# A change to a kernel

A Trainium2 kernel in raw Bass. Each change is traced through the code before it is run; then its result is given, and at the end why.

## The inputs

From the reference program:

~~~python
D_MODEL = 2048
BATCH = 1
SEQ = 256
DEPTH = 1
N_META = 16
CONV_W = D_MODEL // 2
N_CONV_GROUPS = 16
CONV_K = 3
RWKV_W = D_MODEL // 2
HEAD_N = 64
N_RWKV_HEADS = RWKV_W // HEAD_N
DECAY_LORA = 96
AAA_LORA = 96
GATE_LORA = 256
D_FF = 5632
FFN_K = 3
RMS_EPS = 1e-6
GN_EPS = 64e-5
DECAY_SCALE = math.exp(-0.5)
CONV_COLS = 3 * CONV_W
RWKV_COLS = 3 * RWKV_W + DECAY_LORA + AAA_LORA + GATE_LORA
IN_COLS = CONV_COLS + RWKV_COLS
N_MIXERS = 4
HEAD_DIM = 64
N_HEADS = D_MODEL // HEAD_DIM
N_KV_HEADS = N_HEADS // 4
GQA_GROUP = N_HEADS // N_KV_HEADS
WINDOW = 128
Q_BLOCK = 128
DIFF_HEADS = D_MODEL // (2 * HEAD_DIM)
DIFF_V_DIM = 2 * HEAD_DIM
HGRN_HEAD_DIM = 128
HGRN_HEADS = D_MODEL // HGRN_HEAD_DIM
HGRN_CHUNK = 64
IDX_HEADS = 16
IDX_DIM = 64
TOPK_MAX = 256
CONV_WIDTH = 3
NUM_BUCKETS = 32
MAX_DISTANCE = 128
N_SWA = len(range(0, DEPTH, N_MIXERS))
N_DIFF = len(range(1, DEPTH, N_MIXERS))
N_HGRN = len(range(2, DEPTH, N_MIXERS))
SWA_IN = sum(SWA_SPLITS)
def setup_inputs(seed=0):
    out = dict(first_inputs(seed))
    for name, value in second_inputs(seed + 1).items():
        if name != "x":
            out[name + "_2"] = value
    return out
def setup_inputs(seed=0):
    import zlib
    import numpy as np
    out = dict(_drawn_inputs(seed))
    spreads = {}
    factors = {'w_decay_up': 8.0, 'k_k': 7.489, 'ln_x_b': 3.223, 'swa_sinks_2': 5.346}
    for name, (base, spread) in spreads.items():
        noise = np.random.default_rng([zlib.crc32(name.encode()), seed]).standard_normal(out[name].shape)
        drawn = base * np.exp(spread * noise) if base else spread * noise
        out[name] = __import__('jax').numpy.asarray(drawn.astype(out[name].dtype))
    for name, factor in factors.items():
        out[name] = (out[name] * factor).astype(out[name].dtype)
    return out
~~~

## The kernel

This version passes the check below. Parts that the changes do not touch are left out, as marked.

~~~python
import math
from contextlib import ExitStack
import numpy as np
import concourse.bass as bass
from concourse import mybir
F32 = mybir.dt.float32
F32R = mybir.dt.float32r
ALU = mybir.AluOpType
ACT = mybir.ActivationFunctionType
P = 128
D = 2048
KT = D // P
# ... lines 13 to 18 left out
RT = RW // P
HEAD = 64
# ... lines 21 to 44 left out
                  ("a0", RT), ("k_k", RT), ("k_a", RT), ("r_k", RT), ("ln_w", RT), ("ln_b", RT),
                  ("conv_w", 3 * RT), ("conv_ffn", 3 * FT), ("conv_ffn2", 6 * FT)]:
    VEC[_name] = _n
    _n += _w
N_VEC = _n
C = 64
CHUNK_LENGTHS = [64, 64, 64, 64, 16]
# ... lines 52 to 58 stand in the diff
        SLOT[_c, _name] = len(SLOT)
# ... lines 60 to 66 stand in the diff
FILL, USED, ENDED = {}, {}, {}
_n = 0
for (_c, _name), _s in SLOT.items():
    _k = HALVES_OF[_c].get(_name, 0)
    FILL[_s] = range(_n, _n + _k)
    USED[_s] = [FIRST_FILL + x // 2 for x in range(_n, _n + _k) if x % 2]
    for _x in range(_n, _n + _k):
# ... lines 74 to 102 left out
def program(nc, d):
    with ExitStack() as ctx:
        def sem(name):
            return ctx.enter_context(nc.semaphore(name))
# ... lines 107 to 112 left out
        def persistent(name, shape, dt=F32):
            t = at(name, shape, dt, base[0])
            size = 4 * int(np.prod(shape[1:]))
# ... lines 116 to 138 left out
        def region(name, shape, offset, dt=F32):
            return at(name, shape, dt, R + offset)
# ... lines 141 to 147 left out
        ycl = region("ycl", [P, RT, LG], 91072, F32R)
        cum = region("cum", [P, RT, L], 99328)
        pe1 = region("pe1", [P, RT, C + 1], 108032)
        pinv = region("pinv", [P, RT, C], 110112)
        fac = [region("fac0", [P, RT, 2, C], 112160), region("fac1", [P, RT, 2, C], 116256)]
        bk = region("bk", [P, RT, 2, C], 120352)
        lmask = region("lmask", [P, 6, C], 124448)
# ... lines 155 to 161 stand in the diff
        sw = region("sw", [P, RT, L], 136128)
        reset = region("reset", [P, L], 144832)
        zd = region("zd", [P, 4, L], 147904)
        wdu = region("wdu", [LORA, RW], 152256)
        aup = region("aup", [LORA, RW], 156352)
        table = region("table", [32, N_HEADS], 82816)
        onehot = region("onehot", [32, 384], 160448)
# ... lines 169 to 171 left out
        def chunk_buffer(name):
            t = region(name, [P, RT, C], _o[0])
            _o[0] += 4 * RT * C
# ... lines 175 to 183 left out
        tt = at("tt", [P, RT, C], F32, LENT)
        tn = at("tn", [P, RT, C], F32, LENT + 4 * RT * C)
        qb = at("qb", [P, RT, C], F32, LENT + 8 * RT * C)
        zb = at("zb", [P, RT, C], F32, LENT + 12 * RT * C)
        st = region("st", [P, RT, C], 52224)
# ... lines 189 to 192 left out
        ysq = [region("ysq", [P, RT, C], 95200)] * 3 + [kt, bt]
# ... lines 194 to 221 left out
        for name, shape in (("sinks", [P, N_HEADS]), ("nsinks", [P, N_HEADS]), ("negmax", [P, 2, 2, 2]),
                            ("rowsum", [P, 2, 2, 2]), ("rdenom", [P, 2, 2, 2])):
            small.append(at(name, shape, F32, _o[0]))
            _o[0] += 4 * int(np.prod(shape[1:]))
        sinks, nsinks, negmax, rowsum, rdenom = small
        mix2 = region("mix2", [P, KT, SEQ], 52224)
        ps = ctx.enter_context(nc.psum_tensor("ps", [P, 8, 512], F32))
# ... lines 229 to 262 left out
        kt_ready, vb_ready, bt_ready, tn_ready, tt_ready = (sem("kt_ready"), sem("vb_ready"), sem("bt_ready"),
                                                            sem("tn_ready"), sem("tt_ready"))
        am_ready, q_done, q_ready, dn_done, dt_done = (sem("am_ready"), sem("q_done"), sem("q_ready"), sem("dn_done"),
                                                       sem("dt_done"))
        z_done, zb_ready, u_done, u_ready, s_done, st_ready, y_done, y_ready = (
            sem("z_done"), sem("zb_ready"), sem("u_done"), sem("u_ready"), sem("s_done"), sem("st_ready"),
# ... lines 269 to 276 stand in the diff
        nsinks_ready, sink_ready, s_ready, sc_ready, p_ready, sum_ready, pn_ready = (
            sem("nsinks_ready"), sem("sink_ready"), sem("s_ready"), sem("sc_ready"), sem("p_ready"), sem("sum_ready"),
            sem("pn_ready"))
        p_turned, pt_ready, o_done, o_high, o_low = (sem("p_turned"), sem("pt_ready"), sem("o_done"),
                                                     sem("o_high"), sem("o_low"))
        G0, n = {}, 0
# ... lines 283 to 294 left out
        OUTPUTS = ("w_out", "down", "out2")
# ... lines 296 to 314 left out
            return [(b, m * b, m) for b in range(parts)]
        root_column, inverse_column = root[:, 0:3], root[:, 4:7]
        XSPLIT = {"w_in": 0, "gate_up": 1, "in2": 2, "up2": 3}
        PAIRS = D_FF // 512
        OUT_PARTS = [(0, 0, 1024), (0, 1024, D), (1, 0, 1024), (1, 1024, 1536), (1, 1536, D)]
        N_RC = len(CHUNK_LENGTHS)
        T0 = [sum(CHUNK_LENGTHS[:c]) for c in range(N_RC)]
        LAST = N_RC - 1
        Z_BANK = [7] * LAST + [5]
        TA = T0[LAST - 1]
        TILE_HALF = [slice(0, 4), slice(4, 8)]
        def level(c, l):
            return sum(LEVELS[:c]) + l + 1
        def inner(c, l):
            return sum(LEVELS[:c]) - c + l
        def turned_level(c, l):
            return sum(LEVELS[:c]) - c + l + 1
        def not_last(c, l):
            return sum(LEVELS[:c]) - 2 * c + l
        def bank(b):
            return ps[:, b, :].rearrange("p (f t) -> p f t", f=RT)
        def halves(b):
            return ps[:, b:b + 2, 0:4 * C].rearrange("p b (f t) -> p b f t", f=4)
        def by_half(tiles):
            return tiles.rearrange("p (b f) t -> p b f t", b=2)
        def grams(b):
            return ps[:, b:b + 2, :].rearrange("p b (f x t) -> p (b f) x t", f=4, x=2)
        HEAD_ROWS = [slice(0, HEAD), slice(HEAD, P)]
        block = ctx.enter_context(nc.Block())
        @block.sync
        def _(sp):
            def tiles_in(j):
                sp.dma_start(h[:, 2 * j:2 * j + 2, :], d["ht"][:, 2 * j:2 * j + 2, :]).then_inc(h_landed[j], 16)
            constants = [(ones, "ones", consts), (table, "table", consts), (onehot, "onehot", consts),
                         (maskrow, "maskrow", consts), (ident, "ident", consts), (bones, "bones", consts),
                         (aup, "aup", lora_landed), (wdu, "wdu", lora_landed), (reset, "reset", lora_landed),
                         (lmask, "lmask", lora_landed), (gmask, "gmask", lora_landed), (identc, "identc", lora_landed),
                         (center, "center", lora_landed)]
# ... lines 353 to 389 left out
        def _(pool):
# ... lines 391 to 397 left out
            for s, (name, n) in enumerate(SUMS):
# ... lines 399 to 423 left out
                for c, m in enumerate(CHUNK_LENGTHS):
                    t0 = T0[c]
# ... lines 426 to 430 left out
                    if m < C:
# ... lines 432 to 439 left out
        def _(act):
            def high(n, slot):
# ... lines 442 to 448 left out
                act.activation(wh[:, slot], raw[:, slot], ACT.Copy).then_inc(high_ready, 1)
# ... lines 450 to 456 left out
            def square(src, index, n):
                if index >= 2:
                    act.wait_ge(sq_added, index - 1)
                act.activation(sq[:, index % 2, 0:n], src, ACT.Square).then_inc(sq_ready, 1)
            def take_root(name):
                act.wait_ge(ss_done, SUM[name] + 1)
                if name in OUTPUTS:
                    n = TOKENS[name]
                    b, _, m = token_parts(name)[-1]
                    act.activation(root_column[0:m, 0:b + 1], ps[0:m, 0:b + 1, 0], ACT.Sqrt, scale=1.0 / D,
# ... lines 467 to 469 left out
                    act.activation(rstd_post[:, 0:n], ps[:, 2, 0:n], ACT.Copy).then_inc(rstd_ready, 1)
                    return
                for b, col, t, n in sum_parts(name):
                    last = act.activation(root[:, t:t + n], ps[:, b, col:col + n], ACT.Sqrt, scale=1.0 / D, bias=eps[:, 0:1])
                last.then_inc(root_ready, 1)
            def x_tile(name, k, t0, gain):
                n = TOKENS[name]
                act.activation(x_halves(name)[0][:, k, 0:n], h[:, k, t0:t0 + n], ACT.Copy, scale=vcol(gain, k)).then_inc(x_high, 1)
                if FIRST[name]:
                    square(h[:, k, t0:t0 + n], SQ0[name] + k, n)
            def opening(name, tile):
                first = FIRST[name]
                for c in range(8):
# ... lines 483 to 485 left out
                    if c == 0 and first == 0:
                        act.wait_ge(half_landed, 16)
                        act.activation(wh[:, 0, 0], raw[:, 0, 0], ACT.Copy).then_inc(half_high, 1)
# ... lines 489 to 495 left out
                    if c == 0:
                        act.wait_ge(landed[0], 16)
                        act.activation(wh[:, 0, 1], raw[:, 0, 1], ACT.Copy).then_inc(high_ready, 1)
# ... lines 499 to 514 left out
            def mix_group(name, g, src, n):
                if g == 3:
                    x = OUTPUTS.index(name)
                    for k in range(4):
# ... lines 519 to 524 left out
                        else:
                            act.activation(sq_last[:, k - 2, 0:n], ps[:, 4 + k, 0:n], ACT.Square).then_inc(last_sq, 1)
                    return
                if name in WIDE:
                    b = 4 * (g % 2)
                    act.wait_ge(chunk_used, FIRST[name] + (g + 1) * CHUNKS[name])
                    act.activation(second[:], ps[:, b:b + 4, SEQ:2 * SEQ], ACT.Copy).then_inc(second_ready, 1)
# ... lines 532 to 535 left out
                for k in range(4 * g, 4 * g + 4):
                    act.activation(src[:, k, :], src[:, k, :], ACT.Copy, scale=vcol(POST_GAIN[name], k)).then_inc(gained, 1)
            def kept(name):
                return min(FIRST[name] + 4 * CHUNKS[name] + RING - 1, N_CHUNKS)
            def plain(name, evacuate, skipped=0, stops={}, ahead=0, late=0):
                first, per = FIRST[name], CHUNKS[name]
                for g in range(skipped, GROUPS[name]):
# ... lines 543 to 548 left out
                    if name in OUTPUTS and g == GROUPS[name] - 1:
                        count = min(count, per - 1)
                        act.activation(warmed[:, 2 + OUTPUTS.index(name):3 + OUTPUTS.index(name)], eps[:], ACT.Sqrt)
                    head = min(count, 1)
                    highs(start, head, start % RING)
                    if g and g - 1 not in stops:
                        evacuate(g - 1)
                    if count - head > 8:
                        more(start + head, count - head)
                    else:
                        highs(start + head, count - head, (start + head) % RING)
# ... lines 560 to 571 left out
            act.activation(warmed[:, 1:2], eps[:], ACT.Sqrt)
# ... lines 573 to 594 left out
            def lengths(half):
                act.wait_ge(pre_pe, 5 + half)
                act.activation(rkr[:, TILE_HALF[half]], ps[:, 4:8, 0:L], ACT.Sqrt).then_inc(pre_act, 1)
# ... lines 598 to 607 left out
            act.activation(rkr[:], kn[:], ACT.Square).then_inc(pre_act, 1)
# ... lines 609 to 614 left out
            def decays(c):
                n, t0 = CHUNK_LENGTHS[c], T0[c]
# ... lines 617 to 619 left out
                act.activation(pe1[:, :, 1:n + 1], cum[:, :, t0:t0 + n], ACT.Exp, scale=-DECAY_SCALE).then_inc(exp_ready, 1)
                act.activation(pinv[:, :, 0:n], cum[:, :, t0:t0 + n], ACT.Exp, scale=DECAY_SCALE).then_inc(exp_ready, 1)
# ... lines 622 to 624 left out
            highs(52, 8)
            def conv_high(half):
                act.wait_ge(yv_ready, half + 1)
                act.activation(ych[:, TILE_HALF[half]], bg[:], ACT.Copy).then_inc(y_high, 1)
            def refill(s):
                if ENDED.get(s - 2) == 9:
                    conv_high(0)
# ... lines 632 to 641 stand in the diff
                act.activation(ysq[c][:, :, 0:n], bank(7)[:, :, 0:n], ACT.Sqrt, scale=1.0 / HEAD,
                               bias=gn_eps[:, 0:1]).then_inc(yroot_ready, 1)
            def gates(half):
                act.wait_ge(bk_ready, 2 * N_RC)
                for f in range(4 * half, 4 * half + 4):
                    act.wait_ge(gate_done, f + 1)
                    act.activation(gate[:, f], ps[:, f % 4, 0:LG], ACT.Copy)
                    act.activation(gatew[:, f], ps[:, f % 4, 0:LG], ACT.Copy, scale=vcol("ln_w", f)).then_inc(gate_read, 1)
                    if f == 5:
                        conv_high(1)
            for c in range(N_RC):
                n, t0 = CHUNK_LENGTHS[c], T0[c]
                refill(SLOT[c, "gram"])
                act.wait_ge(vb_turned, c + 1)
                act.activation(vb[:], bank(4), ACT.Copy).then_inc(vb_ready, 1)
                if c < LAST:
                    act.wait_ge(b_turned, c + 1)
                    act.activation(bt[:], bank(5), ACT.Copy).then_inc(bt_ready, 1)
                refill(SLOT[c, "turn"])
                for l in range(1, LEVELS[c]):
                    act.wait_ge(q_done, inner(c, l))
                    act.activation(qb[:], bank(4), ACT.Copy).then_inc(q_ready, 1)
                    if l == 1 and c < LAST:
                        decays(c + 1)
                    if l == 2 and c < LAST:
                        act.wait_ge(k_turned, c + 1)
                        act.activation(kt[:], bank(5), ACT.Copy).then_inc(kt_ready, 1)
                    if l == 2 and c:
                        squares_of_y(c - 1)
# ... lines 671 to 674 left out
                        gates(1)
                    refill(SLOT[c, f"P{l}"])
                    if l == LEVELS[c] - 1:
                        act.wait_ge(z_done, c + 1)
                        act.activation(zb[:], bank(Z_BANK[c]), ACT.Copy).then_inc(zb_ready, 1)
                    refill(SLOT[c, f"J{l}"])
                act.wait_ge(u_done, c + 1)
# ... lines 682 to 687 stand in the diff
                    act.wait_ge(taps_done, 2)
# ... lines 689 to 696 stand in the diff
            act.activation(yrh[:, :, TA - TG:LG], yg[:, :, TA - TG:LG], ACT.Copy).then_inc(y_high, 1)
            act.dma_start(h[:], d["ht"]).then_inc(h_again, 16)
            plain("w_out", lambda g: mix_group("w_out", g, mix, LG), ahead=4, late=4)
            take_root("w_out")
            def residual_tile(name, k, t0, gain, base):
                act.wait_ge(h_ready, base + k + 1)
                x_tile(name, k, t0, gain)
            def feed_forward(name, block2):
# ... lines 705 to 711 left out
                def activated(p):
                    act.wait_ge(av_ready, p + P0 + 1)
                    act.activation(acth[:, bass.ds(p * 4, 4), :], av[:], ACT.Copy).then_inc(act_high, 1)
                def low_halves(p, half):
# ... lines 716 to 718 left out
                    act.activation(ups[half][:], ps[:, 4 * half:4 * half + 4, SEQ:2 * SEQ], ACT.Copy).then_inc(ups_ready, 1)
# ... lines 720 to 757 left out
            act.activation(vt[:, 0], ps[:, 4, :], ACT.Copy, scale=rstd_rows[:, 0:1])
            act.activation(vt[:, 1], ps[:, 5, :], ACT.Copy, scale=rstd_rows[:, 1:2]).then_inc(group_read, 1)
            highs(FIRST["in2"] + 22, 3, 2)
            highs(FIRST["in2"] + 25, 3, 1)
            def softmax_pair(i):
# ... lines 763 to 768 left out
                for e in range(2):
                    for b, cols in enumerate((slice(0, QB + 1), slice(QB + 1, SINKW))):
                        last = act.activation(pr[:, s, e, cols], sc[:, s, e, cols], ACT.Exp, scale=-1.0,
# ... lines 772 to 775 left out
            def turn_out(i):
# ... lines 777 to 779 left out
                act.activation(pt[:, i % 2].rearrange("p t q -> p (t q)"),
                               ps[:, 6:8, :].rearrange("p b n -> p (b n)")[:, 0:6 * QB], ACT.Copy).then_inc(pt_ready, 1)
            def out_high(i):
                act.wait_ge(o_done, i + 1)
                act.activation(y2h[:, i], ps[:, 7, SEQ:2 * SEQ], ACT.Copy).then_inc(o_high, 1)
# ... lines 785 to 804 left out
            def rows_of_h(t):
                act.wait_ge(h_turned, t + 1)
                act.activation(ht[:, t], ps[:, 4:8, :].rearrange("p b n -> p (b n)"), ACT.Copy).then_inc(ht_ready, 1)
            def square_rows(g, t):
                if g + t:
                    act.wait_ge(squared, 2 * g + t)
                act.activation(spent[:], ps[:, 2 * g + t, :], ACT.Square, accum_out=squares[:, t, g:g + 1]).then_inc(squared, 1)
            def squares_of_rows(g):
                if g < 3:
# ... lines 814 to 816 left out
                    if g == 2:
                        act.activation(warmed[:, 5:6], eps[:], ACT.Sqrt)
                    return
                act.wait_ge(partial_ready, 1)
                for t in range(2):
# ... lines 822 to 827 left out
                    act.activation(spread[:, t:t + 1], squares[:, t, 3:4], ACT.Sqrt, scale=1.0 / D,
# ... lines 829 to 834 left out
        def _(dve):
# ... lines 836 to 890 left out
            def plain(name, evacuate, skipped=0, stops={}, middles={}, ahead=0, late=0):
                first, per = FIRST[name], CHUNKS[name]
                for g in range(skipped, GROUPS[name]):
# ... lines 894 to 901 left out
                    head = min(count, 1)
                    lows(start, head, start % RING)
                    if g and g - 1 not in stops:
                        evacuate(g - 1)
                    if count - head > 8:
                        more(start + head, count - head)
                    elif g in middles:
                        lows(start + head, 3, (start + head) % RING)
                        middles[g]()
                        lows(start + head + 3, count - head - 3, (start + head + 3) % RING)
                    else:
                        lows(start + head, count - head, (start + head) % RING)
# ... lines 914 to 954 left out
            def keys():
                dve.wait_ge(z_ready, 3)
                for f in range(RT):
                    last = dve.tensor_scalar(kn[:, f], z[:, 4 + f, 1:L + 1], vcol("k_k", f), None, ALU.mult)
# ... lines 959 to 976 left out
            def inverse_lengths(c, half):
                n, t0 = CHUNK_LENGTHS[c], T0[c]
                part = rkr[:, TILE_HALF[half], t0:t0 + n]
                dve.wait_ge(pre_act, 9)
                dve.tensor_scalar(part, part, 1e-12, None, ALU.max).then_inc(dve_step, 1)
                dve.wait_ge(dve_step, steps.add())
                dve.reciprocal(part, part).then_inc(dve_step, 1)
                steps.add()
            def unit_keys(c):
                n, t0 = CHUNK_LENGTHS[c], T0[c]
                dve.wait_ge(dve_step, steps.n)
                dve.scalar_tensor_tensor(kn[:, :, t0:t0 + n], kn[:, :, t0:t0 + n], -1.0, rkr[:, :, t0:t0 + n], ALU.mult,
                                         ALU.mult).then_inc(dve_step, 1)
                dve.wait_ge(dve_step, steps.add())
                dve.scalar_tensor_tensor(b_[:, :, t0:t0 + n], kn[:, :, t0:t0 + n], -1.0, b_[:, :, t0:t0 + n], ALU.mult,
                                         ALU.mult).then_inc(keys_ready, 1)
            def factors(c):
                n, t0 = CHUNK_LENGTHS[c], T0[c]
# ... lines 995 to 997 left out
                if n < C:
                    dve.memset(dst[:, :, :, n:C], 0.0)
                dve.tensor_copy(pend[:, c], pe1[:, :, n])
                dve.tensor_tensor(dst[:, :, 0, 0:n], kn[:, :, t0:t0 + n], pe1[:, :, 0:n], ALU.mult)
# ... lines 1002 to 1034 left out
            inverse_lengths(0, 0)
            lows(46, 1, 2)
            inverse_lengths(0, 1)
            lows(47, 1, 3)
            unit_keys(0)
# ... lines 1040 to 1108 left out
            def refill(s, convolve=True):
                if convolve:
                    conv_rest(s)
                if s in ENDED:
                    return
                for n in (USED.get(s - 2, []) if s - 1 in ENDED else []) + USED.get(s - 1, []):
                    low(n + RING, n % RING)
# ... lines 1116 to 1119 left out
            def bonus_keys(c):
                now = slice(1 + T0[c], 1 + T0[c] + CHUNK_LENGTHS[c])
                zr = z[:, 12:20, now]
                r_k = vec[:, VEC["r_k"]:VEC["r_k"] + RT].unsqueeze(2).broadcast_to([P, RT, CHUNK_LENGTHS[c]])
# ... lines 1124 to 1126 left out
            def bonuses(c, b):
                n, now = CHUNK_LENGTHS[c], slice(1 + T0[c], 1 + T0[c] + CHUNK_LENGTHS[c])
                dve.wait_ge(bonus_done, c + 1)
                dve.tensor_tensor(z[:, 20:28, now], z[:, 20:28, now], bank(b)[:, :, 0:n], ALU.mult).then_inc(bonus_ready, 1)
            def inverse_spread(c, half):
                part = ysq[c][:, TILE_HALF[half], 0:CHUNK_LENGTHS[c]]
                dve.wait_ge(yroot_ready, c + 1)
                dve.reciprocal(part, part).then_inc(dve_step, 1)
                steps.add()
            def unit_y(c):
                n, t0 = CHUNK_LENGTHS[c], T0[c]
                dve.wait_ge(dve_step, steps.n)
                dve.tensor_tensor(kn[:, :, t0:t0 + n], kn[:, :, t0:t0 + n], ysq[c][:, :, 0:n], ALU.mult).then_inc(yn_ready, 1)
# ... lines 1140 to 1147 left out
            def gated(t0, t1, units):
                out = yg[:, :, t0 - TG:t1 - TG]
                dve.wait_ge(yn_ready, units)
                dve.tensor_tensor(out, kn[:, :, t0:t1], gatew[:, :, t0 - TG:t1 - TG], ALU.mult).then_inc(dve_step, 1)
                dve.wait_ge(dve_step, steps.add())
                dve.tensor_tensor(out, out, z[:, 20:28, 1 + t0:1 + t1], ALU.add).then_inc(yg_ready, 1)
            for c in range(N_RC):
                s = SLOT[c, "gram"]
# ... lines 1156 to 1172 left out
                refill(s)
                s = SLOT[c, "turn"]
                conv_read(s)
                dve.wait_ge(am_turned, c + 1)
                dve.tensor_tensor(tn[:], bank(7), over(identc[:], RT), ALU.add).then_inc(tn_ready, 1)
                dve.tensor_tensor(tt[:], bank(6), over(identc[:], RT), ALU.add).then_inc(tt_ready, 1)
# ... lines 1179 to 1182 left out
                refill(s)
                for l in range(1, LEVELS[c]):
                    s = SLOT[c, f"P{l}"]
# ... lines 1186 to 1190 left out
                    refill(s, False)
                    s = SLOT[c, f"J{l}"]
                    conv_read(s)
                    if l < LEVELS[c] - 1:
                        dve.wait_ge(dn_done, not_last(c, l))
                        dve.wait_ge(tn_ready, turned_level(c, l - 1))
                        dve.tensor_tensor(tn[:], tn[:], bank(5), ALU.add).then_inc(tn_ready, 1)
                    dve.wait_ge(dt_done, inner(c, l))
                    dve.wait_ge(tt_ready, level(c, l - 1))
                    dve.tensor_tensor(tt[:], tt[:], bank(6), ALU.add).then_inc(tt_ready, 1)
                    if c == LAST and l == 1:
                        bonuses(c, 4)
# ... lines 1203 to 1227 stand in the diff
                refill(s)
                s = SLOT[c, "output"]
                conv_read(s)
                if c < LAST:
                    dve.wait_ge(s_done, c + 1)
                    ends = pend[:, c].rearrange("p (b f) -> p b f", b=2).unsqueeze(3).broadcast_to([P, 2, 4, C])
                    if c:
                        dve.wait_ge(st_ready, c)
# ... lines 1236 to 1251 stand in the diff
            inverse_spread(LAST, 0)
            inverse_spread(LAST, 1)
            unit_y(LAST)
            gated(TA, L, N_RC)
            dve.wait_ge(yg_ready, 2)
            dve.wait_ge(y_high, 4)
            dve.tensor_tensor(yrl[:, :, TA - TG:LG], yg[:, :, TA - TG:LG], yrh[:, :, TA - TG:LG].bitcast(F32),
                              ALU.subtract).then_inc(y_low, 1)
            refill(s + 1)
# ... lines 1261 to 1407 left out
            def evacuate_in2(g):
                group_full("in2", g)
                r = over(rstd[:, 0:SEQ], 4)
                if g >= 2:
                    f = 4 * g - 8
                    dve.scalar_tensor_tensor(qf[:, f:f + 1, :], ps[:, 0:1, 0:SEQ], HEAD ** -0.5, over(rstd[:, 0:SEQ], 1),
                                             ALU.mult, ALU.mult).then_inc(q_first, 1)
                    ins = dve.scalar_tensor_tensor(qf[:, f + 1:f + 4, :], ps[:, 1:4, 0:SEQ], HEAD ** -0.5,
# ... lines 1416 to 1424 left out
            def head(i, e):
                return 4 * (2 * (i // 4) + e) + i % 4
            def scores(i):
# ... lines 1428 to 1431 left out
                for e in range(2):
                    rev = bias[:, head(i, e), ::-1]
                    sink = nsinks[:, head(i, e):head(i, e) + 1]
# ... lines 1435 to 1512 left out
        def _(pe):
# ... lines 1514 to 1538 left out
            def chunks_of(name, n0, slot0, parity, moving, n, rows, before=None, whole=True):
                per = CHUNKS[name]
                for c in rows:
                    if whole:
                        pe.wait_ge(low_ready, n0 + (c - rows[0] + 1))
                    slot = (slot0 + c - rows[0]) % RING
# ... lines 1545 to 1577 left out
            def square_sum(name):
                output = name in OUTPUTS
                if output:
                    pe.wait_ge(group_read, G0[name] + 3)
                if output:
                    x = OUTPUTS.index(name)
                    for k in range(2):
                        pe.wait_ge(last_sq, 2 * x + k + 1)
                        for b, t, m in token_parts(name):
                            pe.matmul(ps[0:m, b, 0:HEAD], sq_last[:, k, t:t + m], ones[:, 0:HEAD], start=(k == 0), stop=False)
                    pe.wait_ge(sq_added, SQ0[name] + SQUARES[name])
                    for b, t, m in token_parts(name):
                        last = pe.matmul(ps[0:m, b, 0:HEAD], sq_sum[:, t:t + m], ones[:, 0:HEAD], start=False, stop=True)
# ... lines 1591 to 1595 left out
                if output:
# ... lines 1597 to 1604 left out
            def whole(name, moving, halves, n, before):
# ... lines 1606 to 1610 left out
                last_group(name, halves, n)
# ... lines 1612 to 1642 left out
            def head_lengths(half):
                for i in range(4):
                    for rows in HEAD_ROWS:
                        last = pe.matmul(ps[rows, 4 + i, 0:L], bones[rows, rows], rkr[rows, 4 * half + i, :], start=True, stop=True)
# ... lines 1647 to 1698 left out
            def fill(s):
                for x in FILL[s]:
                    n, kk = FIRST_FILL + x // 2, x % 2
                    if x < 96:
                        g, k = 7 + x // 16, x % 16
                        if k == 0:
                            pe.wait_ge(front_read, g - 6)
                        (hi, lo), width = x_conv(k), LG + 2
                    else:
                        k = x - 96
                        if k == 0:
                            pe.wait_ge(gate_read, RT)
                            pe.wait_ge(y_low, 2)
                        (hi, lo), width = y_of(k), LG
                    if kk == 0:
                        pe.wait_ge(low_ready, n + 1)
                    for m in range(4):
                        if m == 2 and x < 96 and k == 0:
                            pe.wait_ge(group_read, g)
                        out = ps[:, m, 0:width]
                        w_high, w_low = wh[:, n % RING, kk, m * P:(m + 1) * P], wl[:, n % RING, kk, m * P:(m + 1) * P]
                        pe.matmul(out, w_high, hi, start=(k == 0), stop=False)
                        pe.matmul(out, w_high, lo, start=False, stop=False)
                        last = pe.matmul(out, w_low, hi, start=False, stop=(x < 96 and k == KT - 1))
                    if kk:
                        last.then_inc(chunk_used, 1)
            def head(b, f, lhs, rhs, crossed=False, start=True, stop=True, n=C, rows=C):
                for e in range(2):
                    o = 64 * (1 - e if crossed else e)
                    last = pe.matmul(ps[o:o + rows, b, C * f:C * f + n], lhs[HEAD_ROWS[e]], rhs[HEAD_ROWS[e]], start=start,
                                     stop=stop)
                return last
            def head_sum(b, f, c, lhs, rhs):
# ... lines 1732 to 1739 stand in the diff
                return head_sum(b, f, c, bones, z[:, 12 + f, 1 + T0[c]:1 + T0[c] + CHUNK_LENGTHS[c]])
            def gates(half):
                pe.wait_ge(gup_landed, 16)
                if not half:
                    pe.wait_ge(group_read, 13)
                for f in range(4 * half, 4 * half + 4):
# ... lines 1746 to 1751 left out
            def finish(c, name):
                if c == LAST and name in ("P2", "J2"):
                    gates(("P2", "J2").index(name))
                fill(SLOT[c, name])
            for c in range(N_RC):
                n, t0 = CHUNK_LENGTHS[c], T0[c]
# ... lines 1758 to 1760 left out
                if c:
                    pe.wait_ge(y_ready, c)
                else:
                    pe.wait_ge(group_read, 6)
                for part in (1, 0):
                    if c and part == 0:
                        pe.wait_ge(st_ready, c)
                    for f in (0, 4, 1, 5, 2, 6, 3, 7):
                        for e in range(2):
                            rows = HEAD_ROWS[1 - e if (f < 4) == (part == 1) else e]
                            last = pe.matmul(ps[rows, 4 + 2 * part + f // 4, P * (f % 4):P * (f % 4 + 1)],
                                             bk[HEAD_ROWS[e], f, part], now[HEAD_ROWS[e], f].rearrange("p x t -> p (x t)"),
                                             start=True, stop=True)
                    last.then_inc(gram_done, 1)
                finish(c, "gram")
                def turn_b(f):
                    return head(5, f, bk[:, f, 0], identc, f >= 4)
# ... lines 1778 to 1784 stand in the diff
                    for f in range(RT):
                        head(7, f, am[0][:, f], identc)
                        last = head(6, f, identc, am[0][:, f], True)
                    last.then_inc(am_turned, 1)
                if c == 0:
                    matrix_turned()
# ... lines 1791 to 1807 left out
                finish(c, "turn")
                for l in range(1, LEVELS[c]):
                    final = l == LEVELS[c] - 1
                    def product(f):
                        return head(4, f, am[l % 2][:, f], tn[:, f], True)
                    def z_chunk(f):
                        return head(Z_BANK[c], f, gak[:, f], vb[:, f], start=(f == 0), stop=(c == 0 and f == RT - 1))
                    def z_state(f):
                        return head(Z_BANK[c], f, now[:, f, 0], st[:, f], f < 4, start=False, stop=(f == 3))
# ... lines 1817 to 1829 left out
                    elif l == 2:
                        if c:
                            pe.wait_ge(bonus_ready, c if c < LAST else N_RC)
                        for f in range(4):
                            product(f)
                            if c < LAST:
                                k_last = turn_k(4 + f)
                        if c < LAST:
# ... lines 1838 to 1857 stand in the diff
                        for f in range(RT):
                            last = product(f)
                            if c:
                                s_last = spread_of(7, c - 1, f)
                        last.then_inc(q_done, 1)
                        if c:
                            s_last.then_inc(spread_done, 1)
                        if c == LAST:
                            for f in range(RT):
                                z_chunk(f)
                            for f in range(4, RT):
                                z_last = z_state(f)
                            z_last.then_inc(z_half, 1)
                    elif l == 4:
                        if c:
                            pe.wait_ge(yroot_ready, c)
# ... lines 1874 to 1896 left out
                    for f in range(RT):
                        last = head(6, f, qb[:, f], tt[:, f])
                        if not final:
                            n_last = head(5, f, tt[:, f], qb[:, f], True)
# ... lines 1901 to 1907 left out
                    if c == LAST and l == 1:
                        pe.wait_ge(bonus_keys_ready, N_RC)
# ... lines 1910 to 1913 left out
                def half_head(b, f, lhs, rhs, crossed, start, stop, n):
                    for e in range(2):
                        rows = HEAD_ROWS[1 - e if crossed else e]
                        last = pe.matmul(ps[rows, b + f // 4, C * (f % 4):C * (f % 4) + n], lhs[HEAD_ROWS[e]], rhs[HEAD_ROWS[e]],
# ... lines 1918 to 1925 left out
                def state_keys(f):
                    return half_head(4, f, kt[:, f], vb[:, f], f < 4, f % 4 == 0, False, C)
                def state_update(f):
                    return half_head(4, f, bt[:, f], ub[:, f], f >= 4, False, f % 4 == 3, C)
                pe.wait_ge(tt_ready, level(c, LEVELS[c] - 1))
                pe.wait_ge(zb_ready, c + 1)
                if c == LAST:
                    pe.wait_ge(yroot_ready, c)
                for f in range(RT):
                    last = head(5, f, tt[:, f], zb[:, f], True)
# ... lines 1936 to 1940 left out
                finish(c, "update")
# ... lines 1942 to 1948 left out
                if c < LAST:
                    for f in range(4):
                        state_keys(4 + f)
                        s_last = state_keys(f)
                    s_last.then_inc(state_half, 1)
# ... lines 1954 to 1956 left out
                    o_last = out_update(4 + f)
                o_last.then_inc(y_done, 1)
                if c < LAST:
                    pe.wait_ge(state_half, c + 1)
                    for f in range(4):
                        state_update(f)
# ... lines 1963 to 1973 stand in the diff
            last.then_inc(spread_done, 1)
            fill(SLOT[LAST, "var"])
            pe.wait_ge(yroot_ready, N_RC)
            pe.wait_ge(bonus_ready, N_RC)
            chunks_of("w_out", FIRST["w_out"] + 4, 0, 1, y_of, LG, range(0, 4))
            pe.wait_ge(y_low, 4)
            chunks_of("w_out", FIRST["w_out"] + 8, 0, 0, y_of, LG, range(4, 8))
            chunks_of("w_out", FIRST["w_out"] + 12, 0, 1, y_of, LG, range(4, 8))
            pe.wait_ge(group_read, G0["w_out"] + 1)
# ... lines 1983 to 2057 left out
            def scores(i):
# ... lines 2059 to 2065 left out
                for b, (q0, cols) in enumerate(((0, slice(0, QB)), (QB, slice(QB, 384)))):
                    for e in range(2):
                        rows = HEAD_ROWS[e]
                        last = pe.matmul(ps[:, 4 + e, cols], qf[rows, i, q0:q0 + QB], kf[rows, g2, 0:QB + q0], start=True, stop=True)
                last.then_inc(s_ready, 1)
            def turn(i):
# ... lines 2072 to 2090 left out
            for i in range(N_PAIRS + 2):
# ... lines 2092 to 2099 left out
                if 1 <= i <= N_PAIRS:
                    turn(i - 1)
# ... lines 2102 to 2150 left out
def _features(v):
    return np.asarray(v).reshape(-1, P).T
def _chunks(w):
    rows, cols = w.shape
    w = w.reshape(rows // 256, 2, P, cols // 512, 512)
    return np.ascontiguousarray(w.transpose(3, 0, 2, 1, 4)).reshape(-1, P, 2, 512)
def _pad(w, axis, n):
    widths = [(0, 0)] * w.ndim
    widths[axis] = (0, n)
    return np.pad(w, widths)
def _lora_parts(v, axis):
    a, b, c = np.split(v, [LORA, 2 * LORA], axis=axis)
    return [_pad(a, axis, P - LORA), _pad(b, axis, P - LORA), c]
def _constants():
    i = np.arange(P)
    same_head = (i[:, None] // C == i[None, :] // C).astype(np.float32)
    src, dst = i[:, None] % C, i[None, :] % C
    lsrc, ldst = i[:, None] % C, np.arange(C)[None, :]
    lmask = np.stack([(lsrc // (2 * m) == ldst // (2 * m)) * (lsrc % (2 * m) < m) * (ldst % (2 * m) >= m)
                      for m in (1, 2, 4, 8, 16, 32)], axis=1)
# ... lines 2171 to 2177 stand in the diff
    ok = (dist >= 0) & (dist < QB)
    near = np.maximum(dist, 0)
    far = np.log(np.maximum(near, 1).astype(np.float32) / np.float32(16)) / np.float32(math.log(8.0))
    bucket = np.where(near < 16, near, np.minimum(16 + (far * 16).astype(np.int32), 31))
    onehot = (np.arange(32)[:, None] == bucket[None, :]) & ok[None, :]
    maskrow = np.broadcast_to(np.where(ok, 0.0, MASKED), (32, 384))
    return {"ident": np.eye(P), "ones": np.ones((P, P)), "bones": same_head, "lmask": lmask, "gmask": gmask,
            "identc": identc, "center": center, "reset": reset, "onehot": onehot, "maskrow": maskrow}
_OUT = (P, 2, D)
def kernel(**inputs):
    import concourse.bacc as bacc
    from concourse.bass_utils import run_bass_kernel_spmd
    a = {k: np.asarray(v) for k, v in inputs.items()}
    hidden = np.concatenate([a["meta_tokens"], a["x"][0]], axis=0)
    conv, rwkv = a["w_in"][:, :3 * RW], a["w_in"][:, 3 * RW:]
    gate_b, gate_c, hx = np.split(conv, 3, axis=1)
    order = np.r_[RW:2 * RW, 0:RW, 2 * RW:3 * RW]
# ... lines 2195 to 2198 left out
    gate, up = np.split(a["w_gate_up"], 2, axis=1)
    gate_up = np.stack([gate.reshape(D, -1, 512), up.reshape(D, -1, 512)], axis=2).reshape(D, -1)
    up2 = a["ffn_w_up_2"][0].reshape(D, 2, -1, 512).transpose(0, 2, 1, 3).reshape(D, -1)
    heads = a["swa_w_in_2"][0][:, :D].reshape(D, 4, 2, 4, HEAD).transpose(0, 1, 3, 2, 4).reshape(D, D)
    in2 = np.concatenate([a["swa_w_in_2"][0][:, D:], heads], axis=1)
    out2 = a["swa_w_out_2"][0].reshape(4, 2, 4, HEAD, D).transpose(0, 2, 1, 3, 4).reshape(D, D)
    mu = np.concatenate(_lora_parts(a["mu_rwkv"][3 * RW:], 0) + [a["mu_rwkv"][order]])
# ... lines 2206 to 2208 left out
    def opened(w):
        return np.concatenate([w[[8 * g + c for g, c in TWO]], w[16:]])
    w_out = _chunks(a["w_out"])
    w_out = w_out[np.r_[0:4, 8:12, 4:8, 12:32]]
    arrays = {
        "ht": hidden.T.reshape(KT, P, L).transpose(1, 0, 2),
        "w_in": _chunks(np.concatenate(columns, axis=1)), "w_out": w_out, "gate_up": opened(_chunks(gate_up)),
        "down": _chunks(a["w_down"]), "in2": opened(_chunks(in2)), "out2": _chunks(out2), "up2": opened(_chunks(up2)),
        "down2": _chunks(a["ffn_w_down_2"][0]),
        "vec": np.concatenate([_features(v) for v in vectors], axis=1),
        "wdu": a["w_decay_up"], "aup": a["a_up"], "gup": a["g_up"].reshape(2, P, RW).transpose(1, 0, 2),
        "gain": a["norm_g_2"][0][3:4], "table": a["rel_bias_table_2"], "sinks": np.broadcast_to(a["swa_sinks_2"][0], (P, N_HEADS)),
        **{k: np.asarray(v, np.float32) for k, v in _constants().items()},
# ... lines 2222 to 2224 left out
    for name, v in arrays.items():
        v = np.ascontiguousarray(v)
# ... lines 2227 to 2231 left out
    return np.ascontiguousarray(out.transpose(1, 0, 2).reshape(SEQ, D))[None]
~~~

## The check

Each version is built for the chip and then run in the instruction-level simulator with its race detector on. The run must end, and the outputs must be finite and agree with the reference within bounds. A version can fail by a data race, a semaphore race, a deadlock, NaN or inf, wrong values, a read of memory that it has not written, or a refusal by the build. The simulator fills memory that was never written with NaN and refuses most reads of bytes that still belong to an earlier tile.

## Change 1, to the kernel above

~~~diff
--- before.py
+++ after.py
@@ -52,7 +52,7 @@
 LEVELS = [6, 6, 6, 6, 4]
 SLOTS_OF = [["gram", "turn"] + [part + str(l) for l in range(1, LEVELS[c]) for part in "PJ"] + ["update", "output"]
             for c in range(len(CHUNK_LENGTHS))]
-SLOTS_OF[-1] += ["center", "var"]
+SLOTS_OF[-1] += ["var"]
 SLOT = {}
 for _c, _names in enumerate(SLOTS_OF):
     for _name in _names:
@@ -60,7 +60,7 @@
 HALVES = {"gram": 2, "turn": 2, "P1": 1, "J1": 2, "P2": 1, "J2": 2, "P3": 1, "J3": 2, "P4": 1, "J4": 2, "P5": 1,
           "J5": 2, "update": 2, "output": 1}
 THIRD_HALVES = {**HALVES, "update": 1, "output": 2}
-LAST_HALVES = {"gram": 2, "turn": 2, "P1": 2, "J1": 2, "J3": 2, "update": 2, "output": 1, "center": 1, "var": 2}
+LAST_HALVES = {"gram": 2, "turn": 2, "P1": 2, "J1": 2, "J3": 2, "update": 2, "output": 2, "var": 2}
 FIRST_HALVES = {**HALVES, "gram": 3, "turn": 1}
 HALVES_OF = [FIRST_HALVES, HALVES, THIRD_HALVES, HALVES, LAST_HALVES]
 FIRST_FILL = 7 * 8
@@ -155,7 +155,7 @@
         gmask = region("gmask", [P, 2, C], 125984)
         identc = region("identc", [P, C], 126496)
         pend = region("pend", [P, len(CHUNK_LENGTHS), RT], 126752)
-        center = region("center", [P, P], 126912)
+        center = region("center", [P, C], 126912)
         b_ = region("b", [P, RT, L], 0)
         kn = region("kn", [P, RT, L], 8704)
         rkr = region("rkr", [P, RT, L], 82816)
@@ -269,8 +269,7 @@
             sem("y_done"), sem("y_ready"))
         keys_ready, bonus_keys_ready, bonus_done, bonus_ready = (sem("keys_ready"), sem("bonus_keys_ready"),
                                                                  sem("bonus_done"), sem("bonus_ready"))
-        centered, ysq_ready, spread_done, yroot_ready = (sem("centered"), sem("ysq_ready"), sem("spread_done"),
-                                                         sem("yroot_ready"))
+        ysq_ready, spread_done, yroot_ready = sem("ysq_ready"), sem("spread_done"), sem("yroot_ready")
         yn_ready, yg_ready, gup_landed, taps_done = sem("yn_ready"), sem("yg_ready"), sem("gup_landed"), sem("taps_done")
         ups_ready = sem("ups_ready")
         rows_turned, rows_ready, q_first = sem("rows_turned"), sem("rows_ready"), sem("q_first")
@@ -632,10 +631,9 @@
                 for n in USED[s]:
                     high(n + RING, n % RING)
             def squares_of_y(c):
-                n, t0, b = CHUNK_LENGTHS[c], T0[c], bank(7)
-                act.wait_ge(centered, c + 1)
-                act.activation(ysq[c][:, :, 0:n], b[:, :, 0:n], ACT.Square)
-                act.activation(kn[:, :, t0:t0 + n], b[:, :, 0:n], ACT.Copy).then_inc(ysq_ready, 1)
+                n, t0 = CHUNK_LENGTHS[c], T0[c]
+                act.wait_ge(y_ready, c + 1)
+                act.activation(ysq[c][:, :, 0:n], kn[:, :, t0:t0 + n], ACT.Square).then_inc(ysq_ready, 1)
             def spread_of_y(c):
                 n = CHUNK_LENGTHS[c]
                 act.wait_ge(spread_done, c + 1)
@@ -682,6 +680,8 @@
                 act.activation(ub[:], bank(5), ACT.Copy).then_inc(u_ready, 1)
                 refill(SLOT[c, "update"])
                 act.wait_ge(y_done, c + 1)
+                if c == LAST:
+                    act.activation(by_half(ysq[c][:, :, 0:n]), halves(6)[:, :, :, 0:n], ACT.Square).then_inc(ysq_ready, 1)
                 act.activation(by_half(kn[:, :, t0:t0 + n]), halves(6)[:, :, :, 0:n], ACT.Copy).then_inc(y_ready, 1)
                 refill(SLOT[c, "output"])
                 if c == LAST - 1:
@@ -689,8 +689,6 @@
                     act.dma_start(gup[:], d["gup"]).then_inc(gup_landed, 16)
             act.wait_ge(yg_ready, 1)
             act.activation(yrh[:, :, 0:TA - TG], yg[:, :, 0:TA - TG], ACT.Copy).then_inc(y_high, 1)
-            squares_of_y(LAST)
-            refill(SLOT[LAST, "center"])
             spread_of_y(LAST)
             refill(SLOT[LAST, "var"])
             act.wait_ge(yg_ready, 2)
@@ -1203,25 +1201,29 @@
                     conv_rest(s - 1)
                     if c < 2 and l in (1, 2):
                         inverse_lengths(2 * c + 1, l - 1)
-                    if c < 2 and l in (4, 5):
-                        inverse_lengths(2 * c + 2, l - 4)
+                    if c == 0 and l == 5:
+                        inverse_lengths(2, 0)
+                    if c == 1 and l in (4, 5):
+                        inverse_lengths(4, l - 4)
                     if c < 2 and l == 3:
                         unit_keys(2 * c + 1)
                     if l == 3 and c < LAST:
                         factors(c + 1)
                     refill(s)
-                    if 0 < c < LAST and l in (4, 5):
-                        inverse_spread(c - 1, l - 4)
+                    if 0 < c < LAST and l == 5:
+                        inverse_spread(c - 1, 0)
                     if c == LAST and l == 2:
                         conv_low(1)
                     if c == LAST and l == 3:
                         inverse_spread(c - 1, 0)
                 s = SLOT[c, "update"]
                 conv_read(s)
-                if c < 2:
-                    unit_keys(2 * c + 2)
+                if c == 0:
+                    inverse_lengths(2, 1)
+                if c == 1:
+                    unit_keys(4)
                 if 0 < c < LAST:
-                    unit_y(c - 1)
+                    inverse_spread(c - 1, 1)
                 if c == LAST:
                     inverse_spread(c - 1, 1)
                     unit_y(c - 1)
@@ -1236,16 +1238,18 @@
                         dve.tensor_tensor(by_half(st[:]), by_half(st[:]), halves(4), ALU.add).then_inc(dve_step, 1)
                         dve.wait_ge(dve_step, steps.add())
                     dve.tensor_tensor(by_half(st[:]), by_half(st[:]) if c else halves(4), ends, ALU.mult).then_inc(st_ready, 1)
+                    if c == 0:
+                        unit_keys(2)
+                    else:
+                        unit_y(c - 1)
                 else:
                     gated_bonus(TG, TA, LAST - 1)
                     gated(TG, TA, LAST - 1)
                 refill(s)
-            s = SLOT[LAST, "center"]
             dve.wait_ge(yg_ready, 1)
             dve.wait_ge(y_high, 3)
             dve.tensor_tensor(yrl[:, :, 0:TA - TG], yg[:, :, 0:TA - TG], yrh[:, :, 0:TA - TG].bitcast(F32),
                               ALU.subtract).then_inc(y_low, 1)
-            refill(s)
             s = SLOT[LAST, "var"]
             gated_bonus(TA, L, N_RC)
             refill(s)
@@ -1732,8 +1736,6 @@
                 for rows in HEAD_ROWS:
                     last = pe.matmul(ps[rows, b, C * f:C * f + CHUNK_LENGTHS[c]], lhs[rows, rows], rhs[rows], start=True, stop=True)
                 return last
-            def center_of(b, c, f):
-                return head_sum(b, f, c, center, kn[:, f, T0[c]:T0[c] + CHUNK_LENGTHS[c]])
             def spread_of(b, c, f):
                 return head_sum(b, f, c, bones, ysq[c][:, f, 0:CHUNK_LENGTHS[c]])
             def bonus_of(b, c, f):
@@ -1778,7 +1780,7 @@
                 def turn_k(f):
                     return head(5, f, bk[:, f, 1], identc, f < 4)
                 def turn_v(f):
-                    return head(4, f, z[:, 20 + f, 1 + t0:1 + t0 + n], identc, f < 4, rows=n)
+                    return head(4, f, z[:, 20 + f, 1 + t0:1 + t0 + n], center, f < 4, rows=n)
                 def matrix_turned():
                     pe.wait_ge(k_masked, c + 1)
                     pe.wait_ge(am_ready, level(c, 0))
@@ -1838,20 +1840,12 @@
                             k_last.then_inc(k_half, 1)
                         for f in range(4):
                             last = product(4 + f)
-                            if c:
-                                c_last = center_of(7, c - 1, f)
                         last.then_inc(q_done, 1)
                         if c < LAST:
                             pe.wait_ge(k_half, c + 1)
-                        for f in range(4):
-                            if c < LAST:
+                            for f in range(4):
                                 k_last = turn_k(f)
-                            if c:
-                                c_last = center_of(7, c - 1, 4 + f)
-                        if c < LAST:
                             k_last.then_inc(k_turned, 1)
-                        if c:
-                            c_last.then_inc(centered, 1)
                     elif l == 3:
                         if c:
                             pe.wait_ge(ysq_ready, c)
@@ -1963,11 +1957,6 @@
                         s_last = state_update(4 + f)
                     s_last.then_inc(s_done, 1)
                 finish(c, "output")
-            pe.wait_ge(y_ready, N_RC)
-            for f in range(RT):
-                last = center_of(7, LAST, f)
-            last.then_inc(centered, 1)
-            fill(SLOT[LAST, "center"])
             pe.wait_ge(ysq_ready, N_RC)
             for f in range(RT):
                 last = spread_of(7, LAST, f)
@@ -2171,7 +2160,7 @@
     t = np.arange(C)[None, :]
     gmask = np.stack([(i[:, None] % C) < t, (i[:, None] % C) <= t], axis=1)
     identc = lsrc == ldst
-    center = np.eye(P) - same_head / HEAD
+    center = identc - 1.0 / HEAD
     reset = np.ones((P, L))
     reset[:, 0:L:C] = 0.0
     dist = np.arange(384) - (QB - 1)
~~~

### Trace

1. The diff in order.
 - Slot list: "center" leaves the last chunk. LAST_HALVES has output 1→2 and no center.
 - `center` shrinks to [P, C] at offset 126912.
 - Semaphore `centered` is gone.
 - ACT `squares_of_y` waits `y_ready` and squares kn from SBUF.
 - ACT, output part of the last chunk: a Square from banks 6-7 into `ysq[LAST]`, incrementing `ysq_ready`, ahead of the Copy into kn.
 - ACT tail: `squares_of_y(LAST)` and the center refill are gone.
 - DVE: `inverse_lengths`, `unit_keys`, `inverse_spread` and `unit_y` move to later points. The center refill goes.
 - PE: `center_of` goes, and `turn_v` takes `center` as its moving operand. The l == 2 product loop loses its centering. In the tail, `pe.wait_ge(y_ready, N_RC)`, the centering matmuls and one fill go.
 - Constants: `center = identc - 1.0 / HEAD`.

2. Halves and slots. The last chunk's sum before is 2+2+2+2+2+2+1+1+2 = 16, and after it is 2·8 = 16. Each earlier chunk has 22, so the total stays 88+16 = 104. Output now holds x = 100, 101 and var holds 102, 103. The half x = 101 has n = 56+50 = 106, so USED moves from center to output. DVE's `refill(SLOT var)` reads USED[s-1] = [106], as the old var refill did. The removed `refill(center)` would have handled USED[output], which was empty because 100 is even. The call `refill(s + 1)` still takes 107. No chunk is lost or doubled.

3. Does the moved half stall? PE at x = 100 waits `low_ready` for 107. Chunk 106 is a refill of n = 102 with a ring of four (slot arguments 46→2, 47→3 and FIRST+4 = 108→0 fit four). That is x = 93 in P1, whose DVE refill comes much earlier. ACT's high for n = 106 stands after its y Copy, and PE reaches that fill without needing that high. No cycle shows here.

4. Arithmetic of the centering. In `turn_v`, lhs is 64 value rows by n tokens and rhs is I - 1/64 on 64 rows. The output is tokens by 64, with the mean over the head removed. z, u, the state and y are linear in vb, so y comes out centered. The bonus still takes z[:, 20:28] uncentered, from z itself. Shapes: `identc` is `lsrc == ldst`, [128, 64], and so is `center`; rows 64-127 repeat the block through i % C, matching HEAD_ROWS. The region only shrinks. `center` still comes in with the constants, on the same semaphore `lora_landed` as `identc`.

5. Count of `ysq_ready`. `squares_of_y(c - 1)` runs at l == 2 for c = 1..4, giving 1..4. The new Square in the last chunk gives 5 = N_RC. PE waits for c at l == 3 and for 5 in the tail. The counts agree. For c < LAST the Square reads kn behind `act.wait_ge(y_ready, c + 1)`, the completion of its own earlier Copy, so the same-engine read is covered.

6. Later DVE work. `unit_keys` still goes 0, 1, 2, 3, 4. For chunk 2 both inverses come first: half 0 at c = 0, l = 5, and half 1 in update. Then `unit_keys(2)` waits `dve_step`. Its consumer `factors(2)` runs at c = 1, l = 3, later on DVE. For chunk 4 the inverses are at l = 4, 5 of c = 1 and `unit_keys(4)` in update.

7. Can ACT overwrite the shared ysq at 95200 while DVE's `unit_y(c-1)` reads it? The read is in output of chunk c. ACT writes it at l == 2 of c+1, after `q_done` of that chunk. Those products need `tn` of c+1, which DVE makes after `unit_y` in its queue, and that queue is strict FIFO by the Trainium skill's TensorE page. The chain passes through a later DVE increment, so this place holds.

8. `ysq[4]` is `bt`. PE last reads bt in `state_update` of chunk 3. ACT writes it after `y_done` reaches 5, incremented by a later matmul, and matmuls complete in program order by the same page. No conflict.

9. Removed waits in the PE tail. The old lines were `pe.wait_ge(y_ready, N_RC)`, centering into bank 7, the fill, then `pe.wait_ge(ysq_ready, N_RC)`. The new tail has only the latter, followed at once by
 `last = spread_of(7, LAST, f)`.
 `head_sum` writes ps[rows, 7, 64f : 64f+16] for f = 0..7.
 Question: has ACT finished with bank 7 at that moment?

10. ACT in the last chunk: `act.wait_ge(y_done, 5)`. Square reads `halves(6)[:, :, :, 0:16]`, banks 6 and 7, columns 64j..64j+15 for j = 0..3, and raises `ysq_ready` to 5. Then Copy reads the same banks and columns into kn and raises `y_ready` to 5. The increment of `ysq_ready` belongs to the Square's completion, so it says nothing of the Copy queued behind it. PE passes its wait once the Square is done and writes bank 7. For f = 0 it writes columns 0..15, for f = 1 columns 64..79, up to f = 3, which are exactly the columns the Copy still reads for tiles 4..7.

11. Is there another edge from the Copy to PE before that write? `finish(LAST, "output")` fills banks 0-3; x = 100 waits only `low_ready` 107, and x = 101 none. `gate_read` and `y_low` were waited for at x = 96. `y_ready` for 5 is waited for nowhere in the printed tail before the spread, and `head_sum` as printed holds no wait. The other `y_ready` wait on PE, `pe.wait_ge(y_ready, c)`, reaches at most 4. Nothing orders Copy against the spread. The Trainium skill's PSUM page adds that a TensorE write and a ScalarE read on one bank × quadrant at once raise a collision and give wrong data.

12. Weighing. The counts, the fold of the centering into the values, and the moved DVE work hold. The unordered pair in bank 7, ACT's Copy out against PE's `spread_of(7, LAST, ...)`, exists on every schedule, since PE is released by the instruction just in front of the Copy. Wrong values in kn could follow, but the detector would meet the access first. The forecast is a data race on PSUM bank 7 at the end of the last chunk.

Verdict before the run: it fails with a data race (chance of passing: 4 in 100).

### Result

The version failed with a data race.

~~~text
PsumBankConflict: PSUM bank conflict (core 0): PE WRITE(ps) and the earlier Activation READ(ps) both use PSUM bank 7, partitions 0-31, and nothing orders them: the earlier instruction is Activation instruction #259 and engine PE is only synchronized with Activation instructions through #258.
Prior Instruction I-1359 : ACT Activation out=[dt.float32@kn_set+256:[[2176, 128], [272, 8], [1, 16]]] in=[dt.float32@ps_set+3072:[[4096, 128], [512, 2], [64, 4], [1, 16]], 0, 1, 0] func=ActivationFunctionType.Copy  update:S[y_ready]++1
Current Instruction I-11049 :  PE Matmult wait:S[ysq_ready]>=5 out=[dt.float32@ps_set+3584:[[4096, 64], [1, 16]]] in=[dt.float32@bt_set:[[512, 64], [1, 16]], dt.float32@bones_set:[[128, 64], [1, 64]]] start_tensor_calc=True stop_tensor_calc=True tile_size=(64, 64) tile_position=(0, 0) 
~~~

## Trying a fix

Steps 9 to 11 found this fault. Activation #259 is the Copy raising `y_ready`; #258 is the Square raising `ysq_ready` to 5, all that the PE matmul I-11049 waits for before writing bank 7. The removed `pe.wait_ge(y_ready, N_RC)` must return beside the `ysq_ready` wait.

~~~diff
--- before.py
+++ after.py
@@ -1958,4 +1958,5 @@
                     s_last.then_inc(s_done, 1)
                 finish(c, "output")
+            pe.wait_ge(y_ready, N_RC)
             pe.wait_ge(ysq_ready, N_RC)
             for f in range(RT):
~~~

`y_ready` reaches 5 with the last chunk's Copy, so the first `spread_of(7, LAST, f)` now follows both reads of bank 7. ACT reaches that Copy after `y_done`, which PE raises before the tail; the wait adds no cycle. The fold of the mean into `turn_v`, the moved DVE steps and the 104 halves recount correctly. What remains is a second fault in left-out lines, such as the rest of the slot bookkeeping. Chance of passing: 87 in 100.

The patched version passed the check.

The pass confirms that a PE wait for the last Copy closes the conflict, with the rest of change 1 kept; the patched version was not run on a chip. The patch cures the fault. "must return" is too strong: raising `ysq_ready` on a compute instruction behind the Copy would also order the pair.

## Why change 1 failed

Deciding rule: an increment on a compute instruction covers that instruction and what its engine completed before it, not the one queued behind it. The message's "only synchronized with ... through" says so.

Before the change, `pe.wait_ge(y_ready, N_RC)` put the y Copy ahead of the centering matmuls into bank 7, and `ysq_ready` was raised by the last read of that bank, the Copy in `squares_of_y`.

A chip could be harmed (not run). By the PSUM page, a TensorE write beside a ScalarE read on one bank × quadrant raises `PSUM_COLLISION` and spoils the read. PE could also overwrite y before it is copied.

The trace in hindsight. The forecast was right, and steps 9 to 11 decided it.

Step 3 needs care in "ACT's high for n = 106 stands after its y Copy". It holds for the call `high(n + RING, n % RING)` with n = 106 in `refill(SLOT[c, "output"])`, which loads chunk 110 and which the fill does not need. It would not hold for the high of chunk 106 itself: P1 of the last chunk holds x = 92 and 93, so USED there is [102], and `refill(SLOT[c, "P1"])` issues that high before the Copy. The fill at x = 100 has n = 106 and does read it, as `wh[:, n % RING, kk, ...]`.

The conclusions of steps 7 and 8, that the reuse of `ysq` and `bt` is safe, are not settled by the failing run alone. The patched version keeps those lines and passes.

To carry over. When a removed stage held a wait and its successor now waits on the first of two reads of a PSUM bank, check that the next writer of that bank waits for the last read, or writes another bank or another quadrant of it.
